# A change to a kernel

A Trainium2 kernel in raw Bass. Each change is traced through the code before it is run; then its result is given, and at the end why.

## The inputs

From the reference program:

~~~python
D_MODEL = 1024
BATCH = 1
SEQ = 512
DEPTH = 2
CHUNK = 64
Q_BLOCK = 128
EPS = 1e-6
MLA_HEADS = 6
MLA_Q_RANK = 256
MLA_KV_RANK = 128
MLA_NOPE = 64
MLA_ROPE = 32
MLA_V = 64
ROPE_THETA = 10000.0
DIFF_HEADS = 6
DIFF_QK = 32
DIFF_V = 2 * DIFF_QK
CH_HEADS = 4
CH_HD = 64
CH_LEFT = 8
CH_BAND = (CH_LEFT + 1) * CHUNK
REL_MAX = 256
N_REL = REL_MAX + CHUNK
MLA_WIDTH = MLA_HEADS * MLA_V
DIFF_WIDTH = DIFF_HEADS * DIFF_V
CH_WIDTH = CH_HEADS * CH_HD
MIX_WIDTH = MLA_WIDTH + DIFF_WIDTH + CH_WIDTH
IN_MLA = MLA_Q_RANK + MLA_KV_RANK + MLA_ROPE
IN_DIFF = 2 * DIFF_HEADS * 2 * DIFF_QK + DIFF_HEADS * DIFF_V
IN_CH = 3 * CH_WIDTH
IN_WIDTH = IN_MLA + IN_DIFF + IN_CH
D_FF = 2816
CONV_W = 3
HEAD_DIM = 64
ROT_DIM = HEAD_DIM // 4
ROPE_THETA_2 = 500000.0
A_Q_HEADS = 8
A_KV_HEADS = 2
A_WINDOW = 128
B_GROUPS = ((128, 1), (512, 4), (2048, 16))
N_B_GROUPS = 3
B_HEADS_PER_GROUP = 4
D_FF_2 = 4 * D_MODEL
PLE_DIM = 256
N_BRANCHES = 2
LN_EPS = 1e-5
B_W = B_HEADS * HEAD_DIM
def setup_inputs(seed=0):
    out = dict(first_inputs(seed))
    for name, value in second_inputs(seed + 1).items():
        if name != "x":
            out[name + "_2"] = value
    return out
def setup_inputs(seed=0):
    import zlib
    import numpy as np
    out = dict(_drawn_inputs(seed))
    spreads = {}
    factors = {'attn_norm': 3.848,
     'mla_q_norm': 8.0,
     'mla_kv_norm': 5.795,
     'diff_norm': 24.944,
     'mla_out_norm': 23.451,
     'chunk_out_norm': 26.044,
     'ffn_norm': 7.211,
     'ffn_conv_b': 6.729,
     'final_norm': 82.061,
     'b_gate_2': 114.825,
     'a_sink_2': 200.0,
     'b_ple_gate_2': 5.865}
    for name, (base, spread) in spreads.items():
        noise = np.random.default_rng([zlib.crc32(name.encode()), seed]).standard_normal(out[name].shape)
        drawn = base * np.exp(spread * noise) if base else spread * noise
        out[name] = __import__('jax').numpy.asarray(drawn.astype(out[name].dtype))
    for name, factor in factors.items():
        out[name] = (out[name] * factor).astype(out[name].dtype)
    return out
~~~

## The kernel

This version passes the check below. Parts that the changes do not touch are left out, as marked.

~~~python
import math
from contextlib import ExitStack
import numpy as np
import concourse.bass as bass
from concourse import mybir
F32 = mybir.dt.float32
F32R = mybir.dt.float32r
I32 = mybir.dt.int32
U8 = mybir.dt.uint8
ALU = mybir.AluOpType
ACT = mybir.ActivationFunctionType
AX = mybir.AxisListType
P = 128
S = 512
NTB = S // P
D = 1024
NC_ = D // P
L = 2
EPS, LN_EPS = 1e-6, 1e-5
# ... lines 20 to 25 stand in the diff
CH_H, CH_HD, CHUNK, REL_MAX = 4, 64, 64, 256
FF1, FF1_C = 2816, 22
# ... lines 28 to 37 left out
N_UNITS = L * (UNITS_1 + UNITS_2)
# ... lines 39 to 42 left out
COL = {}
# ... lines 44 to 48 left out
N_ALL = _at
N_COLS = COL["b_gate", 0]
K1 = dict(mask=0, ident=512, halves=640, ones=642, inv=643, sign=644, qs=645)
# ... lines 52 to 63 stand in the diff
def diff_slope(h):
    return float(np.float32(2.0) ** np.float32(-8.0 * (h + 1) / DIFF_H))
BANK = []
for _n, _ring in ([(4, (0, 1, 2, 3)), (len(ORDER_1), (2, 3)), (8 + 2 * FF1_C + 8 * len(FF1_GROUPS), (2, 3, 0, 1))] * L
# ... lines 68 to 72 left out
        self.unit = self.tile = self.part = self.vgrp = self.chunk = self.val = self.sq = self.norm = 0
# ... lines 74 to 77 left out
def pieces(n_tiles, its):
    at = [k * its // (4 * n_tiles) for k in range(4 * n_tiles)]
    return [at.count(it) for it in range(its)], at[3::4]
class Task:
    def __init__(self, maps, n, kind, scale, vs, base, oc, qb, first, last, **more):
        self.maps, self.n, self.kind, self.scale, self.vs = maps, n, kind, scale, vs
        self.base, self.oc, self.qb, self.first, self.last = base, oc, qb, first, last
        self.more = more
def build(nc, xt, weights, cols, k1, k2, relb, pos_row, pos_col, pt, out):
    ctx = ExitStack()
    with ctx:
        sem = lambda n: ctx.enter_context(nc.semaphore(n))
# ... lines 90 to 93 left out
        def take(nbytes):
            at = top[0]
# ... lines 96 to 105 left out
        raw = [place(f"w_raw{i}", [P, UNIT], F32, take(4096)) for i in range(RING)]
        whi = [place(f"w_hi{i}", [P, UNIT], F32R, take(4096)) for i in range(RING)]
        wlo = [place(f"w_lo{i}", [P, UNIT], F32R, take(4096)) for i in range(RING)]
# ... lines 109 to 112 left out
        col = place("col", [P, N_COLS], F32, col_at)
        small = place("small", [P, 320], F32, take(4 * 320))
        kc1_at = take(4 * N_K1)
        kc1 = place("kc1", [P, N_K1], F32, kc1_at)
        tab_at = take(8192 + 5120 + 2 * KB2)
        bias = place("bias", [P, CH_H, S], F32, tab_at)
        dist = place("dist", [P, 1280], F32, tab_at + 8192)
        cos1 = place("cos1", [P, S], F32, tab_at + 8192 + 5120)
        sin1 = place("sin1", [P, S], F32, tab_at + 8192 + 5120 + KB2)
# ... lines 122 to 140 left out
        vd = O1("vd", [P, NTB, 384])
# ... lines 142 to 187 left out
        ps = ctx.enter_context(nc.psum_tensor("ps", [P, 8, 512], F32))
# ... lines 189 to 193 left out
        acc, acc_sq, shift_by, mean_of = ps[:, 7, :], ps[:, 5, :], ps[:, 6, :], ps[:, 7, :]
# ... lines 195 to 204 left out
        lamt = small[:, 272:288]
# ... lines 206 to 218 left out
        def pcol(name, layer, j):
            c = COL[name, layer] + j
            if c < N_COLS:
                return col[:, c:c + 1]
            c += N_K2 - N_COLS
            return kc2[:, c:c + 1]
# ... lines 225 to 230 stand in the diff
        v_free = sem("v_free")
# ... lines 232 to 237 stand in the diff
        x_shifted = sem("x_shifted")
# ... lines 239 to 243 left out
        hi_ready = sem("hi_ready")
        lo_ready = sem("lo_ready")
# ... lines 246 to 265 left out
        dve_step = sem("dve_step")
        act_step = sem("act_step")
        tab_ready = sem("tab_ready")
        tab_act = sem("tab_act")
# ... lines 270 to 298 left out
        def tasks_1(b, l):
            d, c_, m_ = [], [], []
            dn, mn, cn = natural_out(l)
            for h, qb in ((2 * i + j, qb) for i in range(DIFF_H // 2) for qb in range(NTB) for j in range(2)):
                    n = P * (qb + 1)
                    maps = []
                    for m in range(2):
                        r = slice(64 * (h % 2) + 32 * m, 64 * (h % 2) + 32 * m + 32)
# ... lines 307 to 313 stand in the diff
            for h, qb in ((2 * i + j, qb) for i in range(CH_H // 2) for qb in range(NTB) for j in range(2)):
                    n = P * (qb + 1)
                    r = slice(64 * (h % 2), 64 * (h % 2) + 64)
# ... lines 317 to 336 left out
        def tasks_2(l):
            ts = []
            for h in range(A_QH):
                for qb in range(NTB):
                    k0, k1_ = max(qb - 1, 0), min(qb + 2, NTB)
                    n = P * (k1_ - k0)
                    off = P if qb == 0 else 0
                    kv = h // (A_QH // A_KVH)
                    ts.append(Task([(stack[4 + h % 2][:, qb * P:(qb + 1) * P],
                                     stack[2 * kv][:, k0 * P:k1_ * P], stack[2 * kv + 1][:, k0 * P:k1_ * P])], n, "sink", HD ** -0.5, [v2[:, kb, kv * 64:kv * 64 + 64] for kb in range(k0, k1_)],
                                   0, None, qb, False, False, out=ao[h // 2][:, qb, 64 * (h % 2):64 * (h % 2) + 64], at=len(ts) + 1, stacked=48 * l + 5 + h,
                                   add=kc2[:, K2["wa"] + off:K2["wa"] + off + n], sink=pcol("sink", l, h)))
            for g in range(B_G):
                for h in range(B_HG):
                    for qb in range(NTB):
                        k0, k1_ = (max(qb - 1, 0), min(qb + 2, NTB)) if g == 0 else (qb, qb + 1)
                        n = P * (k1_ - k0)
                        off = P if g == 0 and qb == 0 else 0
                        at = K2[f"w{g}"] + off
                        c = 2 * g + h // 2
                        vo = 128 + 256 * g + 64 * h
                        ts.append(Task([(stack[4 + h % 2][:, qb * P:(qb + 1) * P], stack[2 * (h % 2)][:, k0 * P:k1_ * P],
# ... lines 359 to 361 left out
                                       add=kc2[:, at:at + n], m=md[:, qb, 0, g, h:h + 1], d=md[:, qb, 1, g, h:h + 1], g=g,
# ... lines 363 to 376 left out
        for ts in TASKS.values():
# ... lines 378 to 382 left out
            for t, after in zip(ts, ts[1:] + ts[:1]):
                t.scored = (after if t.more.get("group") == 2 else t).s0 + len(t.maps)
        in_buf = {l: l % 2 for l in range(L)}
        def slots_1(l):
            a, b = in_buf[l], 1 - in_buf[l]
# ... lines 388 to 403 stand in the diff
            return dn + [cn[0], mn[0], mn[1]]
# ... lines 405 to 421 left out
        def _(sp):
# ... lines 423 to 433 left out
            with sp.Fori(1, N_UNITS // RING) as i:
                for s in range(RING):
                    sp.wait_ge(w_split, i * RING + (s + 1 - RING))
                    sp.dma_start(raw[s][:, :], weights[i * RING + s]).then_inc(w_loaded[s], 16)
            for c in range(NC_):
                sp.wait_ge(o_done, c + 1)
                sp.dma_start(out[c * P:(c + 1) * P, :], x[:, c, :]).then_inc(out_done, 16)
# ... lines 441 to 463 stand in the diff
                    load_high(s, i)
                    low_half(s - 1, i)
            low_half(RING - 1, N_UNITS // RING - 1)
        @block.tensor
        def _(pe):
            q = Seq()
            def product(out_ap, w, xx, first, last, need):
                if need is not None:
                    pe.wait_ge(lo_ready, need)
# ... lines 473 to 486 left out
            def chunk_pair(src, kc, end, need):
# ... lines 488 to 490 left out
                pe.wait_ge(hi_ready, need + kc + 1)
# ... lines 492 to 494 left out
                pe.wait_ge(lo_ready, need + kc + 1)
                for j in range(2):
                    last = nc.tensor.matmul(out_[j], whi[slots[j]][:, w], src[1][:, kc, :], start=False, stop=end)
                    if end:
                        last.then_inc(w_used, 1)
# ... lines 500 to 506 stand in the diff
                        pe.wait_ge(lo_ready, need + kc + 1)
                        w, slot = slice(kc * P, (kc + 1) * P), (q.unit + j) % 4
                        product(ps[:, BANK[q.tile + j], :], (whi[slot][:, w], wlo[slot][:, w]),
                                (src[0][:, kc, :], src[1][:, kc, :]), kc == 0, False, None)
                    here(0)
                    for kc in range(lead):
                        chunk_of(0, kc)
# ... lines 514 to 519 stand in the diff
                    q.tile += 2
                    n -= 2
                    need = None
                u0, t0 = q.unit, q.tile
                kcs = list(range(nk))
                def four(i, js):
                    for j in js:
                        free = USE[t0 + j]
                        tile((u0 + j) % 4, BANK[t0 + j], 0, P, P, src, kcs, need, i * 4 + (u0 + j + 1),
                             (i + free) if t0 >= 4 else (free if free else None)).then_inc(w_used, 1)
# ... lines 530 to 549 left out
            def first_sums():
                bank = BANK[q.tile]
                pe.wait_ge(sq_used, q.sq)
                if USE[q.tile]:
                    pe.wait_ge(d_free[bank], USE[q.tile])
                for tb in range(NTB):
                    last = nc.tensor.matmul(ps[:, bank, tb:tb + 1], rx[:, tb * P:(tb + 1) * P], ones, start=True, stop=True)
                last.then_inc(sum_done, 1)
                q.tile += 1
            def first_spread():
# ... lines 560 to 575 left out
                q.bca += copied
            def all_read():
# ... lines 578 to 584 stand in the diff
                    pe.wait_ge(w_split, q.unit + 1)
                    for tb in range(NTB):
                        if u == 0 and q.vgrp:
                            pe.wait_ge(v_free, 4 * (q.vgrp - 1) + tb + 1)
                        for k in range(per):
                            w = slice(k * n, (k + 1) * n)
                            if u == 0 and tb == 0:
                                pe.wait_ge(lo_ready, need + kc + k + 1)
                            xh, xl = rows(src[0], kc + k, tb), rows(src[1], kc + k, tb)
                            o = ps[:, 4 + tb, 0:n]
                            nc.tensor.matmul(o, xh, whi[slot][:, w], start=(u == 0 and k == 0), stop=False)
                            nc.tensor.matmul(o, xh, wlo[slot][:, w], start=False, stop=False)
                            last = nc.tensor.matmul(o, xl, whi[slot][:, w], start=False,
                                                    stop=(u == len(pers) - 1 and k == per - 1))
# ... lines 599 to 606 stand in the diff
            def by4(t, kc, tb):
                return t[:, kc, tb:S:4]
            def quarters(n, src):
# ... lines 610 to 612 left out
            def tile_part(slot, bank, src, k):
                if k == 0:
                    pe.wait_ge(w_split, q.unit + 1)
# ... lines 616 to 624 left out
            def attention_1(ts, slots, fill):
                n = len(ts)
                on0 = q.on
                for it in range(-1, n + 3):
                    if it + 1 < n and ts[it + 1].more["group"]:
                        t = ts[it + 1]
                        maps = [(lq, rk, u.n) for u in ts[it + 1:it + 1 + t.more["group"]] for lq, rk in u.maps]
                        if t.more.get("kcopy"):
                            pe.wait_ge(kcopy, t.more["kcopy"])
                        for tile_n in t.more.get("after", ()):
# ... lines 635 to 713 left out
            def pair_chunk(kc, src, need):
                if kc == 0:
                    pe.wait_ge(lo_ready, need + N_TURN)
                    for j in range(2):
                        pe.wait_ge(w_split, q.unit + j + 1)
                        pe.wait_ge(d_free[BANK[q.tile + j]], USE[q.tile + j])
                chunk_pair(src, kc, kc == NC_ - 1, need)
                if kc == NC_ - 1:
                    q.unit += 2
                    q.tile += 2
# ... lines 724 to 731 stand in the diff
                need = q.chunk
# ... lines 733 to 740 stand in the diff
                M = (mhi, mlo)
# ... lines 742 to 810 left out
                need = q.chunk
# ... lines 812 to 854 left out
            A, B = (hi[0], lo[0]), (hi[1], lo[1])
# ... lines 856 to 872 left out
            for l in range(L):
# ... lines 874 to 926 left out
                need = q.chunk
# ... lines 928 to 934 left out
                need = q.chunk
# ... lines 936 to 953 left out
        def _(dve):
# ... lines 955 to 957 left out
            def link(ins):
                step[0] += 1
                ins.then_inc(dve_step, 1)
                dve.wait_ge(dve_step, step[0])
# ... lines 962 to 972 left out
            def low(src, dst, i):
                dve.wait_ge(hi_ready, q.chunk + 1)
                V.tensor_tensor(dst[1][:, i, :], src, dst[0][:, i, :].bitcast(F32), ALU.subtract).then_inc(lo_ready, 1)
                q.chunk += 1
            def produce(n, val, dst, at=0, where=None):
                where = where or (lambda i, k: tmp[k % 2][:, :])
                v0 = q.val
                for i in range(n + 1):
                    if i < n:
                        if i >= 2:
                            dve.wait_ge(lo_ready, q.chunk)
                        val(i, where(i, v0 + i)).then_inc(val_ready, 1)
# ... lines 985 to 991 stand in the diff
                if c == 1:
                    V.tensor_tensor(to, sq[(q.sq - 2) % 4][:, :], sq[(q.sq - 1) % 4][:, :], ALU.add).then_inc(sq_used, 2)
                elif c > 1:
                    dve.wait_ge(sq_used, q.sq - 1)
                    V.tensor_tensor(to, so_far, sq[(q.sq - 1) % 4][:, :], ALU.add).then_inc(sq_used, 1)
            def add_x(c):
                if 0 < c < NC_ - 1:
                    if c > 1:
                        dve.wait_ge(x_summed, q.mu)
                    V.tensor_tensor(rx[:, :] if c == NC_ - 2 else acc, x[:, 0, :] if c == 1 else acc, x[:, c, :],
                                    ALU.add).then_inc(x_summed, 1)
# ... lines 1003 to 1082 left out
            def attention(l, ts, slots, side):
                n = len(ts)
                for it in range(n + 4):
                    if it < n:
# ... lines 1087 to 1091 left out
                        V.tensor_tensor_reduce(out=slots(it)[0][it % 4][:, 0:t.n], in0=ps[:, S_BANK[s % 3], 0:t.n], in1=t.more["add"],
                                               scale=-t.scale, scalar=3.0e38, op0=ALU.add, op1=ALU.min,
# ... lines 1094 to 1102 left out
                    if 0 <= it - 4 < n:
# ... lines 1104 to 1106 left out
                        if t.kind == "sink":
                            dve.wait_ge(ri_ready, 4 * A_QH * l + t.more["at"])
                            V.tensor_scalar(t.more["out"], o_ap, rinv2(t.s0), None, ALU.mult).then_inc(o2_ready, 1)
                        else:
# ... lines 1111 to 1121 stand in the diff
            def distances():
                dve.wait_ge(pos_in, 32)
                posf = tmp[0]
                pci = small[:, 292:296]
                link(V.tensor_copy(posf[:, :], cos1[:, :].bitcast(I32)))
# ... lines 1127 to 1158 stand in the diff
            def rope_96_turn(t):
                if q.rope:
# ... lines 1161 to 1163 left out
                V.tensor_tensor(tmp[2][R, :], tmp[2][R, :], sin1[R, :], ALU.mult).then_inc(rope_turned, 1)
            def rope_96_add(t):
# ... lines 1166 to 1168 left out
                V.tensor_tensor(t[R, :], t[R, :], tmp[2][R, :], ALU.add).then_inc(rope_done, 1)
# ... lines 1170 to 1175 left out
            kr = tmp[1]
            for l in range(L):
                a, b = in_buf[l], 1 - in_buf[l]
                A, B = (hi[a], lo[a]), (hi[b], lo[b])
# ... lines 1180 to 1187 left out
                V.tensor_scalar(var[:, :, 0:1], ps[:, BANK[q.tile], 0:4].rearrange("p (t w) -> p t w", w=1), 1.0 / D, EPS,
                                ALU.mult, ALU.add).then_inc(free(), 1)
# ... lines 1190 to 1194 left out
                V.tensor_copy(rstx, rst[:, :, 0]).then_inc(tab_ready, 1)
                li = 0.8 - 0.6 * math.exp(-0.3 * l)
                lp = COL["lam", l]
                lv = col[:, lp:lp + 128].rearrange("p (a d) -> p a d", a=4)
# ... lines 1199 to 1206 stand in the diff
                dve.wait_ge(d_free[BANK[q.tile]], USE[q.tile] + 1)
                q.tile -= 3
# ... lines 1209 to 1211 left out
                scaled(dk[0][:, :], BANK[q.tile]).then_inc(free(), 1)
                q.tile += 2
# ... lines 1214 to 1228 stand in the diff
                bank_of = lambda name: BANK[tile_1(l, name)]
                freed = lambda name: d_free[BANK[tile_1(l, name)]]
                landed = lambda name: (d_free[BANK[tile_1(l, name)]], USE[tile_1(l, name)] + 1)
                by_head = lambda t: t.rearrange("p (q h) -> p q h", q=NTB)
                def sum_squares(k):
# ... lines 1234 to 1237 left out
                    elif k == 3:
                        to = by_head(ss[:, 48:64])[:, :, 0:2]
                    else:
# ... lines 1241 to 1246 stand in the diff
                        rope_96_add(kr)
                    if it - 1 in FULL_END:
                        name = FULL[FULL_END.index(it - 1)]
# ... lines 1250 to 1259 left out
                        V.tensor_scalar(var[:, :, 1:2], sums[:, :, 1:2], 1.0 / 128, EPS, ALU.mult, ALU.add).then_inc(freed("stats"), 1)
                    elif it == AT_TURN + 1:
                        dve.wait_ge(kr_turned, l + 1)
                        V.tensor_copy(kr[R, :], ps[R, bank_of("kr"), :]).then_inc(freed("kr"), 1)
# ... lines 1264 to 1268 left out
                    elif it == AT_SPREAD + 1:
                        dve.wait_ge(bc_ready, q.norm)
                        for i in range(3):
                            gain = pcol("q_norm", l, i) if i < 2 else pcol("kv_norm", l, 0)
                            V.scalar_tensor_tensor(out=mval[i][:, :], in0=cc[i][:, :], scalar=gain,
                                                   in1=ps[:, bank_of(("sp0", "sp0", "sp1")[i]), :], op0=ALU.mult,
                                                   op1=ALU.mult).then_inc((bc_used, freed("sp0"), freed("sp1"))[i], 1)
                    elif it == AT_SPREAD + 3:
                        for i in range(3):
                            low(mval[i][:, :], (mhi, mlo), i)
                    elif it == AT_KR:
                        dve.wait_ge(*landed("kr"))
                        rope_96_turn(kr)
                    if ITEM_AT.get(it - 1, " ")[0] == "Q":
                        name = ITEM_AT[it - 1]
                        if name == LAST_ITEM:
                            dve.wait_ge(w_used, q.unit + 3)
                        else:
                            dve.wait_ge(part_done, q.part + list(ITEM_AT).index(it - 1) + 1)
# ... lines 1288 to 1388 left out
            A, B = (hi[0], lo[0]), (hi[1], lo[1])
# ... lines 1390 to 1450 left out
            for l in range(L):
# ... lines 1452 to 1560 left out
                for g in range(FF2_GROUPS):
# ... lines 1562 to 1571 left out
                    for c in range(NC_):
                        tile_ready()
                        V.scalar_tensor_tensor(out=x[:, c, :], in0=x[:, c, :], scalar=ALPHA if g == 0 else 1.0,
                                               in1=ps[:, BANK[q.tile], :], op0=ALU.mult, op1=ALU.add).then_inc(free(), 1)
# ... lines 1576 to 1580 left out
                layer_norm(l, 2, l == L - 1)
        @block.scalar
# ... lines 1583 to 1590 stand in the diff
            def high(src, dst, i, **kw):
                A_(dst[0][:, i, :], src, ACT.Identity if kw else ACT.Copy, **kw).then_inc(hi_ready, 1)
            def split_high(n, dst, at=0, where=None):
# ... lines 1594 to 1598 left out
            def square(src):
                if q.sq >= 4:
                    act.wait_ge(sq_used, q.sq - 3)
                A_(sq[q.sq % 4][:, :], src, ACT.Square).then_inc(sq_ready, 1)
                q.sq += 1
# ... lines 1604 to 1609 stand in the diff
                        x_written(c)
# ... lines 1611 to 1616 stand in the diff
                q.var += 1
                act.wait_ge(var_ready, q.var)
# ... lines 1619 to 1621 left out
            def row_root(k, row):
                A_(root_row, row, ACT.Sqrt, bias=eps_of(k)).then_inc(row_rooted, 1)
            def tile_ready(last=True):
                if last:
                    act.wait_ge(w_used, q.unit + 1)
# ... lines 1627 to 1634 left out
            def take_values(dst, n_units, n, at, scale=None, rope=False):
                q.unit += n_units
                act.wait_ge(w_used, q.unit)
                for tb in range(NTB):
                    kw = {"scale": rstx[:, tb:tb + 1]} if scale else {}
                    if rope:
                        A_(krn[:, tb, :], ps[:, 4 + tb, n - 64:n + 32], ACT.Copy, **kw)
                    A_(dst[:, tb, at:at + n], ps[:, 4 + tb, 0:n], ACT.Copy, **kw).then_inc(v_free, 1)
# ... lines 1643 to 1661 left out
            def attention(ts, slots, stacks, side):
                n = len(ts)
                for it in range(n + 3):
# ... lines 1665 to 1676 left out
                    if 0 <= it - 2 < n:
                        i, t = it - 2, ts[it - 2]
                        act.wait_ge(t_done, t.id + 1)
                        if t.id >= 2:
# ... lines 1681 to 1688 stand in the diff
            tabs = 0
            kr = tmp[1]
            for l in range(L):
                a, b = in_buf[l], 1 - in_buf[l]
                A, B = (hi[a], lo[a]), (hi[b], lo[b])
                if l:
                    prep(lambda c: pcol("attn_norm", 1, c), A)
# ... lines 1696 to 1719 stand in the diff
                freed = lambda name: d_free[BANK[tile_1(l, name)]]
# ... lines 1721 to 1723 left out
                def high_turned(c):
                    q.chunks += 1
# ... lines 1726 to 1731 stand in the diff
                            act.wait_ge(sq_used, q.sq)
                        if 6 * l + k:
# ... lines 1734 to 1799 left out
                for g in FF1_GROUPS:
                    for c in range(g):
                        fc = ff + c
                        for k in range(2):
# ... lines 1804 to 1807 left out
                            A_(cv[k], hb[k][:, 2:S + 2], ACT.Identity, bias=pcol("conv", l, 3 * 44 + j),
                               scale=pcol("conv", l, 2 * 44 + j)).then_inc(act_step, 1)
# ... lines 1810 to 1826 left out
            A, B = (hi[0], lo[0]), (hi[1], lo[1])
# ... lines 1828 to 1952 left out
        at = 0
# ... lines 1954 to 2005 left out
        for at in gates[6:]:
# ... lines 2007 to 2021 left out
def parameter_columns(a):
    cols = np.zeros((P, N_ALL), np.float32)
# ... lines 2024 to 2037 left out
def constants():
    p, c = np.arange(P)[:, None], np.arange(S)[None]
    k1 = np.zeros((P, N_K1), np.float32)
# ... lines 2041 to 2044 left out
    k1[:, K1["ones"]] = 1
    half = MLA_ROPE // 2
    inv = np.float32(10000.0) ** (-np.arange(half, dtype=np.float32) / np.float32(half))
    k1[64:96, K1["inv"]] = np.tile(inv, 2)
# ... lines 2049 to 2055 stand in the diff
    k2[:, K2["w0"]:K2["w0"] + 384] = np.where(abs(p - c3) > 64, NEG, 0.0)
    c1 = np.arange(P)[None]
    k2[:, K2["w1"]:K2["w1"] + P] = np.where(abs(p - c1) > 64, NEG, 0.0)
    k2[:, K2["w2"]:K2["w2"] + P] = np.where((p - c1) % (B_DIL[2] // B_RES[2]) != 0, NEG, 0.0)
    inv = np.float32(500000.0) ** (-np.arange(0, 16, 2, dtype=np.float32) / np.float32(16))
    ang = (np.arange(S, dtype=np.float32)[:, None] * inv[None]).astype(np.float32)
# ... lines 2062 to 2073 left out
def kernel(**inputs):
# ... lines 2075 to 2077 left out
    k1, k2 = constants()
    cols = parameter_columns(a)
# ... lines 2080 to 2092 left out
    args = [nc.dram_tensor(n, v.shape, mybir.dt.from_np(v.dtype), kind="ExternalInput").ap() for n, v in arrays.items()]
    args.append(nc.dram_tensor("out", (D, S), F32, kind="ExternalOutput").ap())
# ... lines 2095 to 2097 left out
~~~

## The check

Each version is built for the chip and then run in the instruction-level simulator with its race detector on. The run must end, and the outputs must be finite and agree with the reference within bounds. A version can fail by a data race, a semaphore race, a deadlock, NaN or inf, wrong values, a read of memory that it has not written, or a refusal by the build. The simulator fills memory that was never written with NaN and refuses most reads of bytes that still belong to an earlier tile.

## Change 1, to the kernel above

~~~diff
--- before.py
+++ after.py
@@ -20,6 +20,7 @@
 NEG = -1e30
 UNIT = 1024
 RING = 4
+OWN_HIGH = 8
 MLA_H, MLA_NOPE, MLA_ROPE, MLA_V = 6, 64, 32, 64
 MLA_QK = MLA_NOPE + MLA_ROPE
 DIFF_H, DIFF_QK, DIFF_V = 6, 32, 64
@@ -52,12 +53,12 @@
 N_K1 = 648
 K2 = dict(wa=0, w0=384, w1=768, w2=896, cos=1024, sin=1536, own=2048, avg=2560, eps=2561, avg0=2563)
 N_K2 = 2564
-ITEM_AT = {28: "Q0", 29: "K0", 31: "V0", 32: "Q1", 34: "V1", 35: "V2", 37: "V3", 38: "Q2", 40: "K1", 41: "Q3", 43: "Q4",
+ITEM_AT = {29: "Q0", 30: "K0", 31: "V0", 32: "Q1", 34: "V1", 35: "V2", 37: "V3", 38: "Q2", 40: "K1", 41: "Q3", 43: "Q4",
            44: "K2", 46: "Q5"}
 LAST_ITEM = "Q5"
-ORDER_1 = ["dq1", "dk1", "cc0", "cc1", "cc2", "dq2", "stats", "dk2", "cq0", "ck0", "cq1", "ck1", "kr", "sp0", "sp1",
+ORDER_1 = ["dq1", "dk1", "cc0", "dq2", "dk2", "cc1", "cc2", "cq0", "ck0", "stats", "cq1", "ck1", "kr", "sp0", "sp1",
            *ITEM_AT.values()]
-FULL = ["dq1", "dk1", "cc0", "cc1", "cc2", "dq2", "dk2", "cq0", "ck0", "cq1", "ck1"]
+FULL = ["dq1", "dk1", "cc0", "dq2", "dk2", "cc1", "cc2", "cq0", "ck0", "cq1", "ck1"]
 TILES_1 = 4 + len(ORDER_1) + 8 + 2 * FF1_C + 8 * len(FF1_GROUPS)
 def tile_1(l, name):
     return l * TILES_1 + 4 + ORDER_1.index(name)
@@ -225,6 +226,9 @@
         w_loaded = [sem(f"w_loaded{i}") for i in range(RING)]
         w_hi_in = [sem(f"w_hi_in{i}") for i in range(RING)]
         w_split = sem("w_split")
+        w_hi_made = sem("w_hi_made")
+        w_first = sem("w_first")
+        w_second = sem("w_second")
         w_used = sem("w_used")
         part_done = sem("part_done")
         d_free = [sem(f"d_free{i}") for i in range(4)]
@@ -232,6 +236,11 @@
         x_in = [sem(f"x_in{c}") for c in range(NC_)]
         out_done = sem("out_done")
         par_in = sem("par_in")
+        gain_in = sem("gain_in")
+        k1_in = sem("k1_in")
+        bias_scaled = sem("bias_scaled")
+        dist_made = sem("dist_made")
+        dist_abs = sem("dist_abs")
         pos_in = sem("pos_in")
         aux_in = sem("aux_in")
         shift_ready = sem("shift_ready")
@@ -307,7 +316,7 @@
                         maps.append((dq[h // 2][r, qb * P:(qb + 1) * P], dk[h // 2][r, 0:n]))
                     off = P * (qb * (qb + 1) // 2)
                     after = [tile_1(l, f"dq{h // 2}"), tile_1(l, f"dk{h // 2}")] if h in (2, 4) and qb == 0 else []
-                    d.append(Task(maps, n, "diff", diff_slope(h), [vd[:, kb, h * 64:h * 64 + 64] for kb in range(qb + 1)],
+                    d.append(Task(maps, n, "diff", -diff_slope(h), [vd[:, kb, h * 64:h * 64 + 64] for kb in range(qb + 1)],
                                   0, None, qb, False, False, add=dist[:, off:off + n], after=after,
                                   out=dn[h // 2][:, qb, 64 * (h % 2):64 * (h % 2) + 64], ss=4 * h + qb,
                                   group=2 - 2 * (h % 2), accum=False))
@@ -388,16 +397,19 @@
             return lambda i: (mk[b][2:6] + mq[b][2:4], mq[b][4:6]) if i < EARLY else (pr[a], pT[a])
         def slots_2(i):
             return pr2, pT2
-        QUARTERS = {it: 2 for it in range(22)}
+        QUARTERS = {it: 1 if it in (4, 8, 12, 16) else 2 for it in range(24)}
         AHEAD_1 = 1
         QUARTERS.update({0: 2 - AHEAD_1})
-        FULL_END = list(range(1, 22, 2))
+        done_by = [AHEAD_1 + sum(QUARTERS[k] for k in range(it + 1)) for it in range(24)]
+        FULL_END = [min(it for it in range(24) if done_by[it] >= 4 * k + 4) for k in range(len(FULL))]
+        assert done_by[-1] == 4 * len(FULL)
+        ANGLES_AT, AT_SINE, AT_BIAS = (2, 4, 6), 9, 11
         CC_END = [FULL_END[FULL.index(f"cc{i}")] for i in range(3)]
-        AT_STATS, AT_TURN, AT_SPREAD, AT_KR = 12, 22, 24, 29
+        AT_STATS, AT_TURN, AT_SPREAD, AT_KR = 20, 24, 25, 29
         AT_FACTOR, AT_SCALE, N_TURN = 44, 46, 5
         SCALE_AT = [AT_SCALE + 2 * k for k in range(N_TURN)]
         AT_PAIR = 64
-        SQUARE_AT = {14: (0, 8), 21: (1, 16), 29: (2, 24), 37: (3, 32), 53: (4, 48), 61: (5, 56)}
+        SQUARE_AT = {22: (0, 8), 25: (1, 16), 30: (2, 24), 37: (3, 32), 53: (4, 48), 61: (5, 56)}
         SUM_AT = {it + 2: k for it, (k, _) in SQUARE_AT.items()}
         def to_square(l):
             dn, mn, cn = natural_out(l)
@@ -441,23 +453,29 @@
             sp.wait_ge(out_done, 16 * NC_)
         @block.gpsimd
         def _(pool):
-            def load_high(s, i, first=False):
-                if not first:
-                    pool.wait_ge(w_used, i * RING + (s + 1 - RING))
+            def load_high(s, i):
+                pool.wait_ge(w_used, i * RING + (s + 1 - RING))
                 pool.dma_start(whi[s][:, :], weights[i * RING + s]).then_inc(w_hi_in[s], 16)
+            def subtract(s, cols=slice(0, UNIT)):
+                return nc.gpsimd.tensor_tensor(wlo[s][:, cols], raw[s][:, cols], whi[s][:, cols].bitcast(F32), ALU.subtract)
             def low_half(s, i):
                 pool.wait_ge(w_loaded[s], i * 16 + 16)
-                pool.wait_ge(w_hi_in[s], i * 16 + 16)
-                nc.gpsimd.tensor_tensor(wlo[s][:, :], raw[s][:, :], whi[s][:, :].bitcast(F32),
-                                        ALU.subtract).then_inc(w_split, 1)
-            for s in range(2):
-                load_high(s, 0, True)
-            for s in range(2):
-                low_half(s, 0)
-            for s in range(2, RING):
-                load_high(s, 0, True)
-            low_half(2, 0)
-            with pool.Fori(1, N_UNITS // RING) as i:
+                pool.wait_ge(w_hi_in[s], i * 16 + 16 - 16 * (OWN_HIGH // RING))
+                subtract(s).then_inc(w_split, 1)
+            pool.wait_ge(w_hi_made, 2)
+            subtract(1, slice(0, 2 * P)).then_inc(w_second, 1)
+            pool.wait_ge(w_first, 1)
+            subtract(1, slice(2 * P, UNIT)).then_inc(w_split, 2)
+            for u in range(2, OWN_HIGH - 1):
+                pool.wait_ge(w_hi_made, u + 1)
+                subtract(u % RING).then_inc(w_split, 1)
+            load_high(0, OWN_HIGH // RING)
+            pool.wait_ge(w_hi_made, OWN_HIGH)
+            subtract(RING - 1).then_inc(w_split, 1)
+            for s in range(1, RING):
+                load_high(s, OWN_HIGH // RING)
+                low_half(s - 1, OWN_HIGH // RING)
+            with pool.Fori(OWN_HIGH // RING + 1, N_UNITS // RING) as i:
                 load_high(0, i)
                 low_half(RING - 1, i - 1)
                 for s in range(1, RING):
@@ -500,7 +518,10 @@
             def dense(n, src, nk, need=None, lead=0):
                 if need is not None and n > 1:
                     def here(j):
-                        pe.wait_ge(w_split, q.unit + j + 1)
+                        if q.unit + j > 1:
+                            pe.wait_ge(w_split, q.unit + j + 1)
+                        else:
+                            pe.wait_ge((w_first, w_second)[j], 1)
                         if USE[q.tile + j]:
                             pe.wait_ge(d_free[BANK[q.tile + j]], USE[q.tile + j])
                     def chunk_of(j, kc):
@@ -514,6 +535,8 @@
                     here(1)
                     for kc in range(lead):
                         chunk_of(1, kc)
+                    if q.unit == 0:
+                        pe.wait_ge(w_split, 2)
                     for kc in range(lead, nk):
                         chunk_pair(src, kc, kc == nk - 1, need)
                     q.unit += 2
@@ -578,7 +601,7 @@
                 for b in range(4):
                     pe.wait_ge(d_free[b], q.freed(b))
                 pe.wait_ge(v_free, 4 * q.vgrp)
-            def values(pers, n, src, need, rows, between=None):
+            def values(pers, n, src, need, rows, between=()):
                 kc = 0
                 for u, per in enumerate(pers):
                     slot = q.unit % 4
@@ -599,8 +622,8 @@
                     last.then_inc(w_used, 1)
                     kc += per
                     q.unit += 1
-                    if u == 0 and between:
-                        between()
+                    if u in between:
+                        between[u]()
                 q.vgrp += 1
             def natural(t, kc, tb):
                 return t[:, kc, tb * P:(tb + 1) * P]
@@ -724,8 +747,8 @@
             def keep_busy(n, rows):
                 for _ in range(n):
                     nc.tensor.matmul(ps[:, 2, :], ident, rows, start=True, stop=True)
-            pe.wait_ge(par_in, 48)
-            keep_busy(1, kc1[:, 0:S])
+            pe.wait_ge(k1_in, 16)
+            keep_busy(2, kc1[:, 0:S])
             for l in range(L):
                 a, b = in_buf[l], 1 - in_buf[l]
                 A, B = (hi[a], lo[a]), (hi[b], lo[b])
@@ -733,8 +756,9 @@
                 q.chunk += NC_
                 dense(2, A, NC_, need, NC_ - 2 if l else 2)
                 q.sq += NC_
-                first_sums()
-                values((2, 2, 2, 2), 384, A, need, natural, first_spread)
+                if l:
+                    first_sums()
+                values((2, 2, 2, 2), 384, A, need, natural, {0: first_spread} if l else {0: first_sums, 1: first_spread})
                 values((3, 3, 2), 288, A, need, natural)
                 mneed = q.chunk
                 q.chunk += 3
@@ -985,7 +1009,7 @@
                         q.val += 1
                     if i:
                         low(where(i - 1, v0 + i - 1), dst, at + i - 1)
-            def add_square(c, n=NC_):
+            def add_square(c, n=NC_, acc=acc):
                 q.sq += 1
                 dve.wait_ge(sq_ready, q.sq)
                 to, so_far = (rx[:, :] if n < NC_ - 1 or c == n - 1 else acc), (rx[:, :] if n < NC_ - 1 else acc)
@@ -1111,11 +1135,15 @@
                             V.tensor_copy(t.more["out"], o_ap).then_inc(o2_ready, 1)
                     side(it)
                 q.s += n
-            dve.wait_ge(par_in, 48)
+            dve.wait_ge(w_hi_made, 1)
+            V.tensor_tensor(wlo[0][:, :], raw[0][:, :], whi[0][:, :].bitcast(F32), ALU.subtract).then_inc(w_first, 1)
+            dve.wait_ge(gain_in, 16)
             for c in range(NC_):
                 prep_low(c, lambda c: pcol("attn_norm", 0, c), (hi[0], lo[0]))
+            dve.wait_ge(k1_in, 16)
+            dve.wait_ge(par_in, 32)
             for c in range(NC_):
-                add_square(c)
+                add_square(c, acc=ps[:, 3, :])
             R = slice(64, 96)
             swap16 = list(range(16, 32)) + list(range(16))
             swap8 = list(range(8, 16)) + list(range(8)) + list(range(16, 32))
@@ -1127,32 +1155,41 @@
                 link(V.tensor_copy(pci, small[:, 296:300].bitcast(I32)))
                 for qb in range(NTB):
                     off, n = P * (qb * (qb + 1) // 2), P * (qb + 1)
-                    V.tensor_scalar(dist[:, off:off + n], posf[:, 0:n], pci[:, qb:qb + 1], None, ALU.subtract).then_inc(tab_ready, 1)
+                    V.tensor_scalar(dist[:, off:off + n], posf[:, 0:n], pci[:, qb:qb + 1], None, ALU.subtract).then_inc(dist_made, 1)
+            corner = slice(S - CHUNK, S)
             def distances_masked():
                 for qb in range(NTB):
-                    off, n = P * (qb * (qb + 1) // 2), P * (qb + 1)
-                    dve.wait_ge(tab_act, qb + 1)
-                    link(V.tensor_tensor(dist[:, off:off + n], kc1[:, S - n:S], dist[:, off:off + n], ALU.subtract))
-            def angles():
+                    at = P * (qb * (qb + 1) // 2) + P * (qb + 1) - CHUNK
+                    d_ = dist[0:CHUNK, at:at + CHUNK]
+                    dve.wait_ge(dist_abs, qb + 1)
+                    link(V.tensor_tensor(d_, d_, kc1[0:CHUNK, corner], ALU.subtract))
+            def bias_masked():
+                dve.wait_ge(bias_scaled, 2 * l + 2)
+                b_ = bias[0:CHUNK, :, corner]
+                link(V.tensor_scalar(b_, b_, NEG, None, ALU.add))
+            def angles(part):
                 posf, ang, tk = tmp[0], tmp[1], tmp[2]
                 C1 = 6.28125
                 C2 = float(np.float32(1.9350051879882812e-03))
                 C3 = 2 * math.pi - C1 - C2
                 MAGIC = 1.5 * 2 ** 23
+                PI = 3.1415925
                 inv = kc1[R, K1["inv"]:K1["inv"] + 1]
-                link(V.tensor_scalar(ang[R, :], posf[R, :], inv, None, ALU.mult))
-                link(V.tensor_scalar(tk[R, :], ang[R, :], 1.0 / (2 * math.pi), MAGIC, ALU.mult, ALU.add))
-                link(V.tensor_scalar(tk[R, :], tk[R, :], MAGIC, None, ALU.subtract))
-                for c_k in (C1, C2, C3):
-                    link(V.scalar_tensor_tensor(out=ang[R, :], in0=tk[R, :], scalar=-c_k, in1=ang[R, :], op0=ALU.mult, op1=ALU.add))
-                PI = 3.1415925
-                link(V.tensor_scalar(sin1[R, :], ang[R, :], PI, -PI, ALU.min, ALU.max))
-                link(V.tensor_scalar(ang[R, :], ang[R, :], math.pi / 2, None, ALU.add))
-                link(V.tensor_scalar(tk[R, :], ang[R, :], math.pi, -2 * math.pi, ALU.is_gt, ALU.mult))
-                link(V.tensor_tensor(ang[R, :], ang[R, :], tk[R, :], ALU.add))
-                V.tensor_scalar(cos1[R, :], ang[R, :], PI, -PI, ALU.min, ALU.max).then_inc(tab_ready, 1)
+                if part == 0:
+                    link(V.tensor_scalar(ang[R, :], posf[R, :], inv, None, ALU.mult))
+                    link(V.tensor_scalar(tk[R, :], ang[R, :], 1.0 / (2 * math.pi), MAGIC, ALU.mult, ALU.add))
+                    link(V.tensor_scalar(tk[R, :], tk[R, :], MAGIC, None, ALU.subtract))
+                elif part == 1:
+                    for c_k in (C1, C2, C3):
+                        link(V.scalar_tensor_tensor(out=ang[R, :], in0=tk[R, :], scalar=-c_k, in1=ang[R, :], op0=ALU.mult, op1=ALU.add))
+                else:
+                    link(V.tensor_scalar(sin1[R, :], ang[R, :], PI, -PI, ALU.min, ALU.max))
+                    link(V.tensor_scalar(ang[R, :], ang[R, :], math.pi / 2, None, ALU.add))
+                    link(V.tensor_scalar(tk[R, :], ang[R, :], math.pi, -2 * math.pi, ALU.is_gt, ALU.mult))
+                    link(V.tensor_tensor(ang[R, :], ang[R, :], tk[R, :], ALU.add))
+                    V.tensor_scalar(cos1[R, :], ang[R, :], PI, -PI, ALU.min, ALU.max).then_inc(tab_ready, 1)
             def signed_sine():
-                dve.wait_ge(tab_act, NTB + 2)
+                dve.wait_ge(tab_act, 3)
                 V.memset(cos1[0:64, :], 1.0)
                 link(V.tensor_scalar(sin1[R, :], sin1[R, :], kc1[R, K1["sign"]:K1["sign"] + 1], None, ALU.mult))
                 link(V.tensor_copy(cos1[96:128, :], sin1[R, :]))
@@ -1199,8 +1236,7 @@
                 link(V.tensor_tensor(tmp[2][:, 0:64].rearrange("p (a d) -> p a d", a=2), lv[:, 0:4:2, :], lv[:, 1:4:2, :], ALU.mult))
                 V.reduce_sum(lamt[:, 0:2], tmp[2][:, 0:64].rearrange("p (a d) -> p a d", a=2), axis=AX.X).then_inc(tab_ready, 1)
                 if l == 0:
-                    dve.wait_ge(tab_ready, NTB + 2)
-                    angles()
+                    dve.wait_ge(tab_ready, 2)
                 def query(i, bank):
                     return V.scalar_tensor_tensor(out=dq[i][:, :], in0=ps[:, bank, :], scalar=kc1[:, K1["qs"] + i:K1["qs"] + i + 1],
                                                   in1=rx[:, :], op0=ALU.mult, op1=ALU.mult)
@@ -1214,15 +1250,9 @@
                 q.unit += 7
                 if l == 0:
                     distances_masked()
-                    signed_sine()
-                dve.wait_ge(tab_act, NTB + 3 + l)
+                dve.wait_ge(tab_act, 1 + 3 * l)
                 link(V.tensor_tensor(lamt[:, 4:5], lamt[:, 3:4], lamt[:, 2:3], ALU.subtract))
                 link(V.tensor_scalar(lamt[:, 4:5], lamt[:, 4:5], -li, None, ALU.add))
-                dve.wait_ge(aux_in, 32 + 16 * l)
-                for h in range(CH_H):
-                    last = V.scalar_tensor_tensor(out=bias[:, h, :], in0=bias[:, h, :], scalar=CH_HD ** 0.5,
-                                                  in1=kc1[:, 0:S], op0=ALU.mult, op1=ALU.add)
-                link(last)
                 mval = [tmp[0], tmp[2], cc[2]]
                 dest = dict(cq0=cq[b][0], cq1=cq[b][1], ck0=ck[b][0], ck1=ck[b][1], cc0=cc[0], cc1=cc[1], cc2=cc[2],
                             dk1=dk[1], dk2=dk[2])
@@ -1241,6 +1271,12 @@
                         to = by_head(ss[:, 24:48])[:, :, 2 * k - 8:2 * k - 6]
                     V.reduce_sum(to, v, axis=AX.X).then_inc(out_summed, 1)
                 def side(it):
+                    if l == 0 and it in ANGLES_AT:
+                        angles(ANGLES_AT.index(it))
+                    elif l == 0 and it == AT_SINE + 3:
+                        signed_sine()
+                    elif it == AT_BIAS + 5:
+                        bias_masked()
                     if it in SUM_AT:
                         sum_squares(SUM_AT[it])
                     if it == AT_KR + 1:
@@ -1583,8 +1619,9 @@
         def _(act):
             q = Seq()
             A_ = nc.scalar.activation
-            act.dma_start(kc1[:, :], k1).then_inc(par_in, 16)
-            act.dma_start(col[:, 0:N_COLS // 2], cols[:, 0:N_COLS // 2]).then_inc(par_in, 16)
+            act.dma_start(col[:, 0:NC_], cols[:, 0:NC_]).then_inc(gain_in, 16)
+            act.dma_start(kc1[:, :], k1).then_inc(k1_in, 16)
+            act.dma_start(col[:, NC_:N_COLS // 2], cols[:, NC_:N_COLS // 2]).then_inc(par_in, 16)
             act.dma_start(col[:, N_COLS // 2:N_COLS], cols[:, N_COLS // 2:N_COLS]).then_inc(par_in, 16)
             act.dma_start(cos1[:, :].bitcast(I32), pos_row).then_inc(pos_in, 16)
             act.dma_start(small[:, 296:300].bitcast(I32), pos_col).then_inc(pos_in, 16)
@@ -1604,6 +1641,11 @@
             def x_written(c):
                 t = q.tile - NC_ + c
                 act.wait_ge(d_free[BANK[t]], USE[t] + 1)
+            def own_high(u):
+                act.wait_ge(w_loaded[u % RING], 16 * (u // RING) + 16)
+                if u >= RING:
+                    act.wait_ge(w_used, u - RING + 1)
+                A_(whi[u % RING][:, :], raw[u % RING][:, :], ACT.Copy).then_inc(w_hi_made, 1)
             def prep(gain, dst, ready=True):
                 for c in range(NC_):
                     if ready:
@@ -1611,6 +1653,8 @@
                     else:
                         act.wait_ge(x_in[c], 16)
                     A_(dst[0][:, c, :], x[:, c, :], ACT.Copy, scale=gain(c)).then_inc(hi_ready, 1)
+                    if not ready and c in (1, 5, 7):
+                        own_high({1: 1, 5: 2, 7: 3}[c])
                 for c in range(NC_):
                     square(x[:, c, :])
             def root(n_cols):
@@ -1681,8 +1725,13 @@
                             act.wait_ge(pv_done, t.id - 1)
                         A_(slots(i)[1][t.id % 2][:, 0:t.n], ps[:, TO_BANK[i % 3], 0:t.n], ACT.Copy).then_inc(pt_ready, 1)
                     side(it)
-            act.wait_ge(par_in, 48)
+            own_high(0)
+            act.wait_ge(gain_in, 16)
             prep(lambda c: pcol("attn_norm", 0, c), (hi[0], lo[0]), ready=False)
+            act.wait_ge(k1_in, 16)
+            act.wait_ge(par_in, 32)
+            for u in range(RING, RING + 2):
+                own_high(u)
             act.dma_start(bias[:, 0:2, :], relb[0][:, 0:2, :]).then_inc(aux_in, 16)
             act.dma_start(bias[:, 2:4, :], relb[0][:, 2:4, :]).then_inc(aux_in, 16)
             R = slice(64, 96)
@@ -1696,24 +1745,25 @@
                 if l == 0:
                     for qb in range(NTB):
                         off, n = P * (qb * (qb + 1) // 2), P * (qb + 1)
-                        tabs += 1
-                        act.wait_ge(tab_ready, tabs)
-                        A_(dist[:, off:off + n], dist[:, off:off + n], ACT.Abs).then_inc(tab_act, 1)
+                        act.wait_ge(dist_made, qb + 1)
+                        A_(dist[:, off:off + n], dist[:, off:off + n], ACT.Abs).then_inc(dist_abs, 1)
                 q.tile += 2
                 act.wait_ge(d_free[BANK[q.tile]], USE[q.tile] + 1)
                 A_(sdv[:, :, 0:1], var[:, :, 0:1], ACT.Sqrt).then_inc(sd_ready, 1)
                 q.tile += 1
                 q.norm += 1
+                if l == 0:
+                    own_high(RING + 2)
                 act.wait_ge(bc_ready, q.norm)
                 A_(rx[:, :], ps[:, BANK[q.tile], :], ACT.Copy).then_inc(free(), 1)
+                if l == 0:
+                    own_high(RING + 3)
+                q.unit += 2
+                act.wait_ge(tab_ready, tabs + 1)
+                take_values(vd, 4, 384, 0, True)
+                act.wait_ge(tab_ready, tabs + 2)
+                A_(lamt[:, 2:4], lamt[:, 0:2], ACT.Exp).then_inc(tab_act, 1)
                 tabs += 2 + (l == 0)
-                act.wait_ge(tab_ready, tabs)
-                if l == 0:
-                    A_(sin1[R, :], sin1[R, :], ACT.Sin).then_inc(tab_act, 1)
-                    A_(cos1[R, :], cos1[R, :], ACT.Sin).then_inc(tab_act, 1)
-                A_(lamt[:, 2:4], lamt[:, 0:2], ACT.Exp).then_inc(tab_act, 1)
-                q.unit += 2
-                take_values(vd, 4, 384, 0, True)
                 take_values(vc, 3, 256, 0, True, True)
                 mval = [tmp[0], tmp[2], cc[2]]
                 bank_of = lambda name: BANK[tile_1(l, name)]
@@ -1726,6 +1776,14 @@
                     act.wait_ge(chunk_turned, q.chunks)
                     A_(A[0][:, c, :], ps[:, C_BANK[c], :], ACT.Copy, scale=gains[c]).then_inc(hi_ready, 1)
                 def side(it):
+                    if it in (AT_BIAS, AT_BIAS + 2):
+                        h = it - AT_BIAS
+                        act.wait_ge(aux_in, 32 + 16 * l)
+                        A_(bias[:, h:h + 2, :], bias[:, h:h + 2, :], ACT.Copy, scale=CH_HD ** 0.5).then_inc(bias_scaled, 1)
+                    elif l == 0 and it == AT_SINE:
+                        act.wait_ge(tab_ready, 3)
+                        A_(sin1[R, :], sin1[R, :], ACT.Sin).then_inc(tab_act, 1)
+                        A_(cos1[R, :], cos1[R, :], ACT.Sin).then_inc(tab_act, 1)
                     if it in SQUARE_AT:
                         k, n_out = SQUARE_AT[it]
                         if k == 0:
@@ -2049,7 +2107,7 @@
     k1[64:80, K1["sign"]] = -1
     k1[80:96, K1["sign"]] = 1
     for h in range(DIFF_H):
-        k1[64 * (h % 2):64 * (h % 2) + 64, K1["qs"] + h // 2] = DIFF_QK ** -0.5 / diff_slope(h)
+        k1[64 * (h % 2):64 * (h % 2) + 64, K1["qs"] + h // 2] = -DIFF_QK ** -0.5 / diff_slope(h)
     k2 = np.zeros((P, N_K2), np.float32)
     c3 = np.arange(384)[None] - P
     k2[:, K2["wa"]:K2["wa"] + 384] = np.where(abs(p - c3) > 128, NEG, 0.0)
~~~

### Trace

1. The hunks in order.
 - Constants: `OWN_HIGH`, a new `ITEM_AT`, and new orders of `ORDER_1` and `FULL`.
 - Semaphores: `w_hi_made`, `w_first`, `w_second`, `gain_in`, `k1_in`, `bias_scaled`, `dist_made`, `dist_abs`.
 - Diff tasks: the sign of `scale`, with `qs` following in the last hunk.
 - Schedule: `QUARTERS`, `FULL_END`, `AT_*`, `SQUARE_AT`.
 - Pool: the first 8 high halves come from ScalarE; only later ones are cast by DMA.
 - PE: `dense` waits on `w_first`/`w_second`; `first_sums` moves inside `values` for layer 0; the warm-up waits on `k1_in`.
 - VectorE: `add_square` uses bank 3 at the start, unit 0's low half is made here, and distances, masks and angles are split up.
 - ScalarE: DMAs split, `own_high`, and Sin and bias scaling in `side`.

2. Counts of `w_split`. VectorE makes `wlo[0]` and increments `w_first`. Pool subtracts columns 0:256 of unit 1 (`w_second`), waits `w_first`, subtracts 256:1024 and adds 2. Units 2..6 add 5, giving 7; unit 7 gives 8; `low_half(0..2, 2)` gives 11. The Fori starts at i=3 with `low_half(3, 2)`, giving 12. `w_split` ≥ u+1 therefore shows that unit u's low half is ready.

3. Is the DMA count right? `low_half(s,2)` waits `w_hi_in[s]` ≥ 48-32 = 16, its first cast DMA. At i=3 it waits 32, the second. `w_loaded[s]` ≥ 48 is the third load of raw, which is right.

4. Can a buffer be overwritten early? SP reloads `raw[0]` at `w_split` ≥ 1. That first becomes true at 2, after Pool waited `w_first`, so both ScalarE's and VectorE's reads are over. `own_high(4)` writes `whi[0]` after `w_used` ≥ 1, and PE had waited `w_first`. `own_high(5)` needs `w_used` ≥ 2, after PE's `pe.wait_ge(w_split, 2)`. `wlo[0]` for unit 4 follows `w_hi_made` ≥ 5, which carries the same order. `load_high(0,2)` needs `w_used` ≥ 5, so unit 4 is consumed.

5. Does `dense` read an unfinished part of `wlo[1]`? With lead 2 the second tile alone reads columns 0:256, exactly those covered by `w_second`. The remaining chunks follow `w_split` ≥ 2.

6. Does the start deadlock? ScalarE does high 0, then chunks, with highs 1, 2, 3 at c=1, 5, 7, then squares. Squares from the fifth need VectorE's `add_square`, which needs `k1_in` and `par_in` 32; both remaining parameter DMAs deliver 32. `own_high(4)` and `(5)` need units 0 and 1 consumed, for which PE needs hi/lo chunks but no squares. PE's `values` unit 2 is followed by `first_sums` (sq_used 8 = 2+6), and unit 3 by `first_spread`. `own_high(6)` needs `w_used` 3, reached before `first_sums`. `own_high(7)` needs 4, reached before `first_spread`. Units 4 and 5 were converted earlier. Pool's wait of `w_used` 5 precedes unit 7's subtract, and unit 4 does not depend on unit 7. No cycle.

7. Banks. `values` now writes banks 4..7 before the squares are summed, so the old accumulator in bank 7 would collide. The call passes `acc=ps[:, 3, :]`. Bank 3 is first written by `first_spread`, after PE waited `sq_used` 8. The warm-up uses bank 2, the pair banks 0 and 1. Each sum reads at most one PSUM operand, and the last writes `rx`.

8. `tab_ready` in layer 0 is 1 for `rstx`, 2 for lambda, 3 for angles. ScalarE waits 1, 2, then 3 at it=9, while angles end at VectorE's it=6. `tabs` becomes 3 and, with layer 0's FFN, 47, so layer 1 waits 48 and 49. `tab_act` is Exp 1, Sin 2, Sin 3. VectorE waits 1 before attention, 3 at it=12, and 1+3=4 in layer 1. These agree.

9. Do `tmp[0..2]` survive until its 2, 4, 6? Printed writers include lambda in `tmp[2]` (read under `tab_ready` 2, which VectorE waits), `kr` at it=25 and `mval` at it=26, all outside the interval. Some lines between are left out.

10. Signs and masks. Formerly slope·(qk·c/slope + mask − |d|). Now −slope·(−qk·c/slope + |d|), with +1e30 in the corner. It is the same value wherever `t.scale` multiplies the sum. The corner is rows 0:64, the last 64 columns of each diagonal block; with 64-wide chunks and 8 left chunks over 512 columns nothing else is masked, provided the omitted table is that mask. Bias is times 8 by ScalarE at its 11 and 13 (`bias_scaled` 2 per layer), and NEG is added at 16 after that wait. Diff outputs fill the first 24 tasks by `SQUARE_AT`'s 24 at it 30, so chunk tasks start later.

11. The schedule by hand. `done_by` is 2,4,6,8,9,11,13,15,16,18,20,22,23,25,27,29,30,32,34,36,38,40,42,44. `FULL_END` is 1,3,6,8,10,13,15,17,19,21,23. The assertion 44 = 4·11 holds. Heads 2 and 4 (tasks 8 and 16) are scored at its 7 and 15; dk1 is evacuated at 4 and dk2 at 11.

12. Ring (2,3): ck0 bank 2, stats bank 3, cq1 bank 2, ck1 bank 3, kr bank 2, sp0 bank 3, sp1 bank 2. stats at 20 follows cq0's release at 18; ck1 at 22 follows stats' release at 21; kr at 24 follows cq1 at 22; sp0 at 25 follows ck1 at 24. sp1 at 25 needs kr's release at VectorE's 25, whose input was issued at PE's 24. That is tight, but no cycle appears. Lows are at 28 and Q0 at 29, in order.

13. Are `cols[:, 0:8]` layer 0's `attn_norm` columns, and do the packed weight units follow `FULL`? The table and packing loop are left out, so this stays open. Nothing printed contradicts either.

14. Forecast: the riskiest new access is ScalarE's write of `whi[0]` for unit 4, closed by `act.wait_ge(w_used, u - RING + 1)`. No printed fault remains; the doubt lies in omitted packing and in the moved iterations. A pass is expected.

Verdict before the run: it passes the check (chance of passing: 77 in 100).

### Result

The version failed with a data race.

~~~text
RaceCondition: Single-core race (core 0)
WRITE(tmp2_73) without proper synchronization with prior op READ(tmp2_73) which is DVE instruction #305, but this WRITE is only synchronized with DVE instructions through #302.
Prior Instruction I-16078 : DVE TensorTensor wait:S[hi_ready]>=10 out=[dt.float32r@mlo_101_set+512:[[1536, 128], [1, 512]]] in=[dt.float32@tmp2_73_set:[[512, 128], [1, 512]], dt.float32@mhi_100_set+512:[[1536, 128], [1, 512]]] op=AluOpType.subtract  update:S[lo_ready]++1
Current Instruction I-16087 : DVE StreamShuffle wait:S[d_free2]>=8 out=[dt.float32@tmp2_73_set+32768:[[512, 32], [1, 512]]] in=[dt.float32@tmp1_72_set+32768:[[512, 32], [1, 512]]] mask=(16, 17, 18, 19, 20, 21, 22, 23, 24, 25, 26, 27, 28, 29, 30, 31, 0, 1, 2, 3, 4, 5, 6, 7, 8, 9, 10, 11, 12, 13, 14, 15)  update:S[dve_step]++1
~~~

## Why change 1 failed

Another version passed the same check. Against the failing version:

~~~diff
--- before.py
+++ after.py
@@ -1314,6 +1314,7 @@
                             low(mval[i][:, :], (mhi, mlo), i)
                     elif it == AT_KR:
                         dve.wait_ge(*landed("kr"))
+                        dve.wait_ge(lo_ready, q.chunk)
                         rope_96_turn(kr)
                     if ITEM_AT.get(it - 1, " ")[0] == "Q":
                         name = ITEM_AT[it - 1]
~~~

In layer 0, VectorE's `low(mval[i][:, :], (mhi, mlo), i)` runs at iteration `AT_SPREAD + 3` = 28. `mval[1]` is `tmp[2]`, and the wait is `hi_ready` ≥ 8+2 = 10: this is I-16078, #305. `elif it == AT_KR` follows at 29, where `rope_96_turn(kr)` shuffles into partitions 64 to 96 of `tmp[2]`: I-16087. Its wait, `landed("kr")` (`d_free2` ≥ 8), is met by VectorE's own copy of kr at iteration 25, so it says nothing of #305; the order known there ends at #302.

The checker's rule, from the message, is that queue order does not release this earlier VectorE read. Before the change the lows ran at 27 and Q0 was issued at 28. Likely PE's wait for those lows then returned to VectorE through an attention wait; those lines are left out. Now 28 and 29 adjoin, and Q0 moves to 29.

The repair, `dve.wait_ge(lo_ready, q.chunk)`, waits for 11, all three lows, and so truly orders the pair.

A chip is likely unharmed (not run). The Trainium skill's TensorE page gives VectorE a strict FIFO queue, and its VectorE page measures a read-after-write hazard, removed by one intervening op. Here a later op overwrites an earlier read with the third low between, though the page states nothing for write-after-read.

On a chip. Only the checker objects to this; by the code and the pages no harm to the result on a chip follows (not run).

The trace in hindsight. Step 9 was too narrow in its question. It asked whether `tmp[0..2]` survive iterations 2 to 6 and set aside "`mval` at it=26, all outside the interval", so it never followed `tmp[2]` onward to its next writer. Step 12 closed the same place with "Lows are at 28 and Q0 at 29, in order", which checks the consumer of `mlo` but not the reuse of the source.

The diff prints `AT_STATS, AT_TURN, AT_SPREAD, AT_KR = 20, 24, 25, 29`. Moving `AT_SPREAD` from 24 to 25 with `AT_KR` fixed cuts the distance between the lows and the turn from 2 iterations to 1. `mval = [tmp[0], tmp[2], cc[2]]` and the printed `tmp[2][R, :]` lines of the turn show the shared buffer, and the only printed wait before the turn is `landed("kr")`, whose count VectorE raised itself.

The recounted `done_by`, `FULL_END` and bank numbers of the other steps stand. Step 13's open question about packing had no bearing. Step 14's "No printed fault remains" is false, and with it the forecast of a pass.

To carry over. When schedule constants move, list every scratch buffer reused between the moved steps and find, for each reuse on VectorE, a wait that shows the earlier read done, directly or through another engine, or an explicit drain. A wait that an instruction of the same engine older than that read already satisfied does not show the read done.
